# A change to a kernel

A Trainium2 kernel in raw Bass. Each change is traced through the code before it is run; then its result is given, and at the end why.

## The inputs

From the reference program:

~~~python
D_MODEL = 1024
BATCH = 1
SEQ = 512
DEPTH = 1
HEAD_DIM = 64
A_Q_HEADS = 8
A_KV_HEADS = 2
A_WINDOW = 128
B_GROUPS = ((128, 1), (512, 4), (2048, 16))
B_HEADS_PER_GROUP = 8
A_WIDTH = A_Q_HEADS * HEAD_DIM
B_WIDTH = B_HEADS_PER_GROUP * HEAD_DIM
N_BRANCHES = 2
N_BUCKETS = 32
MAX_DISTANCE = 1024
REL_HEADS = A_Q_HEADS + len(B_GROUPS) * B_HEADS_PER_GROUP
PROJ_SIZES = (A_WIDTH, A_KV_HEADS * HEAD_DIM, A_KV_HEADS * HEAD_DIM,
              len(B_GROUPS) * B_WIDTH, len(B_GROUPS) * B_WIDTH, len(B_GROUPS) * B_WIDTH,
              A_WIDTH, B_WIDTH, N_BRANCHES * D_MODEL)
IN_WIDTH = sum(PROJ_SIZES)
EPS = 1e-6
NEG_INF = -1e30
DEPTH_2 = 2
D_MIX = D_MODEL
A_HEADS = 4
A_WIDTH_2 = A_HEADS * HEAD_DIM
A_CHUNK = 128
B_HEADS = 8
B_DK = 64
B_DV = 64
B_WIDTH_2 = B_HEADS * B_DV
B_CONV = 4
B_CHUNK = 64
C_HEADS = 4
C_DK = 32
C_DV = 64
C_KEY = C_HEADS * C_DK
C_WIDTH = C_HEADS * C_DV
C_RANK = 16
C_TAU = 16.0
C_CHUNK = 64
D_FF = 2816
EPS_2 = 1e-5
def setup_inputs(seed=0):
    out = dict(first_inputs(seed))
    for name, value in second_inputs(seed + 1).items():
        if name != "x":
            out[name + "_2"] = value
    return out
def setup_inputs(seed=0):
    import zlib
    import numpy as np
    out = dict(_drawn_inputs(seed))
    spreads = {}
    factors = {'norm_gain': 8.0,
     'q_norm_a': 8.0,
     'k_norm_a': 8.0,
     'q_norm_b': 8.0,
     'k_norm_b': 8.0,
     'sink_a': 8.0,
     'b_merge': 8.0,
     'sgu_ln_g_2': 8.0,
     'sgu_ln_b_2': 58.326,
     'sgu_b_2': 3.52,
     'gdn_norm_g_2': 2.719,
     'gla_gate_up_2': 3.661,
     'gla_gate_b_2': 8.0,
     'gla_norm_g_2': 5.053}
    for name, (base, spread) in spreads.items():
        noise = np.random.default_rng([zlib.crc32(name.encode()), seed]).standard_normal(out[name].shape)
        drawn = base * np.exp(spread * noise) if base else spread * noise
        out[name] = jnp.asarray(drawn.astype(out[name].dtype))
    for name, factor in factors.items():
        out[name] = (out[name] * factor).astype(out[name].dtype)
    return out
~~~

## The kernel

This version passes the check below. Parts that the changes do not touch are left out, as marked.

~~~python
from contextlib import ExitStack
import numpy as np
import concourse.bass as bass
from concourse import mybir
F32 = mybir.dt.float32
F32R = mybir.dt.float32r
ALU = mybir.AluOpType
ACT = mybir.ActivationFunctionType
AXX = mybir.AxisListType.X
P = 128
TOK = 512
D = 1024
KT = D // P
DFF = 2816
FT = DFF // P
LAYERS = 2
# ... lines 17 to 19 left out
CH = 64
NCH = TOK // CH
PAIRS = 4
UP = 2 * FT // 2
DOWN = 2 * KT
INP = 14
# ... lines 26 to 28 left out
OFF_IN = UP + DOWN
# ... lines 30 to 78 left out
    put("keep", np.tile((np.arange(TOK) % CH != 0)[None, :], (P, 1)))
# ... lines 80 to 90 left out
CONST_AT, CONSTS = const_columns()
NC = CONSTS.shape[1]
PK_LN, PK_CONV, PK_GN, PK_LAN, PK_ALOG, PK_DT, PK_GB, PK_UP = 0, 48, 96, 97, 98, 99, 100, 104
NPK = 232
SG_G, SG_B, SG_BS, SG_W = 0, 256, 512, 768
# ... lines 96 to 110 left out
def program(nc, stream, pk, sg, consts, consts2, rel, p1, x_in, out):
    base = BASE
    with ExitStack() as ctx:
        scr_t = nc.dram_tensor("bias_rows", (4, P, 8, 512), F32)
# ... lines 115 to 138 left out
        pkt = sb("pkt", 196 + NC * 4 / K1 + 0.03125, [P, NPK])
# ... lines 140 to 147 left out
        tmp = sb("tmp", 168, [P, 6, TOK])
        zs = sb("zs", 180, [P, PAIRS, TOK])
        rows = sb("rows", 188, [P, TOK])
        gam = sb("gam", 190, [P, TOK])
# ... lines 152 to 158 left out
        nega = sb("nega", 192.875, [P, 8])
        state = sb("state", 193, [P, 2, PAIRS, CH])
        unew = sb("unew", 195, [P, PAIRS, CH])
        au = sb("au", 144, [P, 2, TOK])
        av = sb("av", 148, [P, 4, 256])
        cqk = sb("cqk", 152, [P, 2, TOK])
        cr = sb("cr", 156, [P, 2, TOK])
        cv = sb("cv", 160, [P, 4, 256])
        sgp = sb("sgp", 136, [P, NSG])
        bcum = sb("bcum", 164, [P, TOK])
        la = sb("la", 166, [P, TOK])
# ... lines 170 to 173 left out
        stat = sb("stat", 132, [P, 4, 6])
        mv = sb("mv", 132.125, [P, 4, 2])
        sgt = sb("sgt", 132.25, [P, 4])
        gtA = sb("gtA", 132.5, [P, NCH])
        cols = sb("cols", 206.25, [P, 8])
        ps = nc.alloc_psum_tensor("ps", [P, 8, TOK], F32)
# ... lines 180 to 183 left out
        sgw = sgp[:, SG_W:SG_W + 512].rearrange("p (h i) -> p h i", i=P)
# ... lines 185 to 210 left out
        def C(name, *shape):
            a, w = CONST_AT[name]
            v = cst[:, a:a + w]
            return v
# ... lines 215 to 220 left out
        def chunks(v):
            return v.rearrange("p (c t) -> p c t", t=CH)
        landed = [sem("landed0"), sem("landed1")]
        evac = [sem("evac0"), sem("evac1")]
# ... lines 225 to 227 left out
        def n_evac(l, p, off):
            n = (min(off, OFF_DN1) + (max(off - OFF_IN, 0) if off <= OFF_DN2 else OFF_DN2 - OFF_IN)) // 2
            if p:
                n += max(min(off, OFF_IN) - OFF_DN1, 0) // 2 + max(off - OFF_DN2, 0) // 2
            return l * (E0_PER + p * 2 * KT) + BASE_E + n
        def c_no(l, off):
            return l * PER + base + off
        BASE_E = base // 2
        E0_PER = (OFF_DN1 + OFF_DN2 - OFF_IN) // 2
        N_CHUNKS = base + LAYERS * PER + 2
# ... lines 238 to 292 stand in the diff
                            t = 2 * q + k
                            sh = 3 - tap
                            if tap == 2:
# ... lines 296 to 298 left out
                            y = qkv[:, t, sh:TOK]
                            m += 1
                            c = PK_CONV + 4 * t + tap
# ... lines 302 to 333 stand in the diff
                nc.vector.scalar_tensor_tensor(out=tiles[t], in0=tiles[t], scalar=factors[t], in1=tmp[:, 4 + t % 2, :],
                                               op0=ALU.mult, op1=ALU.mult).then_inc(s["hn_d"], 1)
                if then:
                    dve.wait_ge(s["hn_d"], n + 1)
                    then(t)
        HN = 8 + 2 + 4 + 0
        def qk_tiles():
            return [qkv[:, t, :] for t in range(8)]
        def o_tiles():
            return [oT[:, pr, :] for pr in range(PAIRS)]
        def oA_tiles():
            return [oA[:, a, :] for a in range(2)]
# ... lines 346 to 362 stand in the diff
                    mm = te.matmul(ps[64 * (c % 2):64 * (c % 2) + 64, h, (c // 2) * CH:(c // 2 + 1) * CH],
                                   tmp[32 * h:32 * h + 32, 1, c * CH:(c + 1) * CH],
                                   cqk[32 * h:32 * h + 32, 0, c * CH:(c + 1) * CH], start=True, stop=True)
            mm.then_inc(s["ga_ps2"], 1)
            pe.wait_ge(s["ga_dve"], l * 16 + 7)
            for t in range(4):
                mm = te.transpose(ps[:, 5, t * P:(t + 1) * P], cqk[:, 1, t * P:(t + 1) * P], C("ident"))
            mm.then_inc(s["ga_ps2"], 1)
            pe.wait_ge(s["ga_act2"], l * 1 + 1)
            pe.wait_ge(s["sg_dve"], l * 16 + 16)
            pe.sem_inc(s["apart_pe"], 1)
            for c in range(NCH):
                b, t = 64 * (c % 2), c // 2
                for h in range(4):
                    mm = te.matmul(ps[32 * h:32 * h + 32, 6 + c % 2, t * CH:(t + 1) * CH], kdA[b:b + 64, t, 32 * h:32 * h + 32],
                                   cv[b:b + 64, t, 64 * h:64 * h + 64], start=True, stop=True)
            mm.then_inc(s["ga_ps2"], 1)
            pe.wait_ge(s["ga_dve"], l * 16 + 16)
# ... lines 381 to 388 left out
            pe.wait_ge(s["hn_std"], l * 14 + 10)
            pe.sem_inc(s["apart_pe"], 1)
# ... lines 391 to 463 left out
            pe.sem_inc(s["apart_pe"], 1)
            HEADS = [(pr, b) for pr in range(PAIRS) for b in (0, 64)]
            for c in range(NCH):
                st = state[:, c % 2]
                pe.wait_ge(s["rc_st"], l * 9 + c + 1)
                pe.sem_inc(s["apart_pe"], 1)
                for pr, b in HEADS:
                    mm = te.matmul(ps[b:b + 64, 0, pr * CH:(pr + 1) * CH], nwT[b:b + 64, pr, c, :], st[b:b + 64, pr, :], start=True, stop=True)
                mm.then_inc(s["rc_u"], 1)
                pe.wait_ge(s["rc_un"], l * 8 + c + 1)
                pe.sem_inc(s["apart_pe"], 1)
                for pr, b in HEADS:
                    mm = te.matmul(ps[b:b + 64, 3, pr * CH:(pr + 1) * CH], kN[b:b + 64, pr, c, :], unew[b:b + 64, pr, :], start=True, stop=True)
                mm.then_inc(s["rc_ds"], 1)
                if c >= 2:
                    pe.wait_ge(s["rc_ov"], l * 8 + c - 1)
                    pe.sem_inc(s["apart_pe"], 1)
                for pr, b in HEADS:
                    dst = ps[b:b + 64, 1 + c % 2, pr * CH:(pr + 1) * CH]
                    te.matmul(dst, st[b:b + 64, pr, :], qT[b:b + 64, pr, c * CH:(c + 1) * CH], start=True, stop=False)
                    mm = te.matmul(dst, unew[b:b + 64, pr, :], pT[b:b + 64, pr, c, :], start=False, stop=True)
                mm.then_inc(s["rc_o"], 1)
            heads_norm_pe(pe, 4, hn + 10)
# ... lines 487 to 514 stand in the diff
            for a in range(2):
                for b in range(2):
                    ac.activation(oA[:, a, :].rearrange("p (t b i) -> p b t i", b=2, i=CH)[:, b], ps[:, 2 * a + b, 0:256].rearrange("p (t i) -> p t i", i=CH),
                                  ACT.Copy).then_inc(s["ga_o"], 1)
            act.wait_ge(s["ga_o"], l * 4 + 4)
            heads_norm_act(act, oA_tiles(), hn + 8, 1.0, eps_col("eps2"))
            ac.activation(gam[0:8, :], rows[0:8, :], ACT.Sigmoid).then_inc(s["gt_act"], 1)
            mix_hi(l, act, ((0, au[:, 0, :], "mixA", 1), (1, au[:, 1, :], "mixA", 2), (6, cr[:, 0, :], "mixC", 1), (7, cr[:, 1, :], "mixC", 2)), 0)
            act.wait_ge(s["tok_ps"], l * 2 + 1)
            ac.activation(kN[:, :, :, :], ps[:, 0:4, :].rearrange("p a (c t) -> p a c t", t=CH), ACT.Copy).then_inc(s["tok_sb"], 1)
            for pr in range(PAIRS):
                b4, d0 = 4 * (pr % 2), l * 44 + pr * 11 + 1
                act.wait_ge(s["dp_dve"], d0 + 2)
                ac.activation(tmp[:, 1, :], ps[:, b4, :], ACT.Exp).then_inc(s["dp_act"], 1)
                act.wait_ge(s["dp_dve"], d0 + 3)
                ac.activation(tmp[:, 2, :], tmp[:, 2, :], ACT.Exp).then_inc(s["dp_act"], 1)
                act.wait_ge(s["dp_dve"], d0 + 4)
                ac.activation(tmp[:, 0, :], tmp[:, 0, :], ACT.Exp, scale=-1.0).then_inc(s["dp_act"], 1)
            act.wait_ge(s["dp_dve"], l * 44 + 45)
            ac.activation(gtot[:, :, :], glast[:, :, :], ACT.Exp).then_inc(s["kv_act"], 1)
            ac.activation(egN[:, :, :], gN[:, :, :], ACT.Exp).then_inc(s["kv_act"], 1)
            act.wait_ge(s["kv_dve"], l * 6 + 1)
            ac.activation(kdN[:, :, :], kdN[:, :, :], ACT.Exp).then_inc(s["kv_act"], 1)
            with act.Fori(0, 5) as lev:
                for pr in range(PAIRS):
                    act.wait_ge(s["lv_x"], l * 20 + lev * 4 + pr + 5)
                    act.wait_ge(s["lv_t"], l * 20 + lev * 4 + pr + 1)
                    ac.activation(Xb[:, pr, :, :], chunks(ps[:, pr, :]), ACT.Copy).then_inc(s["lv_act"], 1)
            act.wait_ge(s["wu_ps"], l * 2 + 1)
            ac.activation(nwT[:, :, :, :], ps[:, 0:4, :].rearrange("p a (c t) -> p a c t", t=CH), ACT.Copy, scale=-1.0).then_inc(s["wu_sb"], 1)
# ... lines 545 to 549 left out
            heads_norm_act(act, o_tiles(), hn + 10, 1.0, eps_col("eps2"))
# ... lines 551 to 555 left out
        def mix_rest(l, pool, tiles, n0):
            for m, (k, src) in enumerate(tiles):
                pool.wait_ge(s["mix_hi"], l * 8 + n0 + m + 1)
                nc.gpsimd.tensor_tensor(xl[:, k, :], src, xh[:, k, :].bitcast(F32), ALU.subtract).then_inc(s["mix_lo"], 1)
        def mixer_pool(l, pool):
            gp = nc.gpsimd
            pool.wait_ge(s["sgp_in"], l * 16 + 16)
            gp.tensor_tensor(sgw, sgw, C("upper128").unsqueeze(1).to_broadcast([P, 4, P]), ALU.mult).then_inc(s["sg_pool"], 1)
            pool.wait_ge(s["sg_dve"], l * 16 + 13)
            gp.tensor_tensor(av[:, :, :], av[:, :, :], sgp[:, SG_G:SG_G + 256].unsqueeze(1).to_broadcast([P, 4, 256]), ALU.mult).then_inc(s["sg_pool"], 1)
            pool.wait_ge(s["sg_pool"], l * 3 + 2)
            gp.tensor_tensor(av[:, :, :], av[:, :, :], sgp[:, SG_B:SG_B + 256].unsqueeze(1).to_broadcast([P, 4, 256]), ALU.add).then_inc(s["sg_pool"], 1)
            mix_rest(l, pool, ((0, au[:, 0, :]), (1, au[:, 1, :]), (6, cr[:, 0, :]), (7, cr[:, 1, :])), 0)
            for pr in range(PAIRS):
# ... lines 570 to 572 left out
                gp.tensor_tensor(pT[:, pr], pT[:, pr], bc(C("upper64")), ALU.mult).then_inc(s["dp_pool"], 1)
                pool.wait_ge(s["dp_act"], l * 12 + pr * 3 + 2)
                pool.wait_ge(s["dp_pool"], p0)
                gp.tensor_tensor(chunks(tmp[:, 3, :]), chunks(tmp[:, 2, :]), bc(C("strict64")), ALU.mult).then_inc(s["dp_pool"], 1)
                pool.wait_ge(s["dp_dve"], d0 + 8)
                gp.tensor_tensor(chunks(tmp[:, 5, :]), LT[:, pr], bc(C("upT1")), ALU.mult).then_inc(s["dp_pool"], 1)
                pool.wait_ge(s["dp_pool"], p0 + 3)
                gp.tensor_tensor(TT[:, pr], bc(C("eye64")), chunks(tmp[:, 5, :]), ALU.subtract).then_inc(s["dp_pool"], 1)
                pool.wait_ge(s["dp_dve"], d0 + 10)
                gp.tensor_tensor(chunks(tmp[:, 4, :]), chunks(tmp[:, 4, :]), bc(C("low1")), ALU.mult).then_inc(s["dp_pool"], 1)
                pool.wait_ge(s["dp_pool"], p0 + 5)
                gp.tensor_tensor(Tm[:, pr], bc(C("eye64")), chunks(tmp[:, 4, :]), ALU.subtract).then_inc(s["dp_pool"], 1)
            a0 = CONST_AT["upT2"][0]
            with pool.Fori(0, 5) as lev:
                for pr in range(PAIRS):
                    pool.wait_ge(s["lv_x"], l * 20 + lev * 4 + pr + 1)
                    pool.sem_inc(s["apart_pool"], 1)
                    gp.tensor_tensor(chunks(tmp[:, pr, :]), LT[:, pr], bc(cst[:, bass.ds(lev * 64 + a0, 64)]), ALU.mult).then_inc(s["lv_pool"], 1)
            mix_rest(l, pool, [(2 + pr, oT[:, pr, :]) for pr in range(PAIRS)], 4)
        def mixer_dve(l, dve):
# ... lines 593 to 644 stand in the diff
            dve.wait_ge(s["ga_ps2"], l * 4 + 1)
            up4 = C("upper64").unsqueeze(1).to_broadcast([P, 16, CH])
            for h in range(4):
                ve.tensor_tensor(pA[:, h], ps[:, h, 0:256].rearrange("p (t i) -> p t i", i=CH), up4[:, 0:4, :], ALU.mult).then_inc(*((s["ga_dve"], 1) if h == 3 else (s["ga_pA"], 1)))
            dve.wait_ge(s["ga_ps2"], l * 4 + 3)
            for c in range(NCH - 1):
                ve.scalar_tensor_tensor(out=stA[:, c + 1, :], in0=stA[:, c, :], scalar=gtA[:, c:c + 1], in1=ps[:, 6 + c % 2, (c // 2) * CH:(c // 2 + 1) * CH],
                                        op0=ALU.mult, op1=ALU.add).then_inc(s["ga_dve"], 1)
                dve.wait_ge(s["ga_dve"], a0 + 9 + c)
            ve.memset(state[:, 0], 0.0).then_inc(s["rc_st"], 1)
            ve.memset(nega[0:1, 1:2], 0.0).then_inc(s["ga_dve"], 1)
            def gate(a):
                ve.tensor_tensor(cr[:, a, :], cr[:, a, :], oA[:, a, :], ALU.mult).then_inc(s["mixC"], 1)
            heads_norm_dve(dve, oA_tiles(), [pkt[:, PK_LAN:PK_LAN + 1]] * 2, hn + 8, gate)
# ... lines 659 to 665 left out
            for pr in range(PAIRS):
# ... lines 667 to 674 left out
                ve.tensor_tensor(chunks(tmp[:, 0, :]), R, col(gN[:, :, pr]), ALU.subtract).then_inc(s["dp_dve"], 1)
# ... lines 676 to 749 left out
        def block1_pool(pool):
# ... lines 751 to 761 left out
            for g in range(4):
                src = brow[0:8, g, :].unsqueeze(1).to_broadcast([8, P, 512])
                pool.dma_start(scr[g].rearrange("m h r -> h m r"), src).then_inc(s["b_scr"], 16)
            pool.wait_ge(s["b_scr"], 64)
            def toeplitz(g, dst, p0, n, m0, m, first):
                src = bass.AP(scr_t, g * P * 8 * 512 + first, [[8 * 512 - 1, n], [512, 8], [1, m]])
# ... lines 768 to 889 left out
        def block1_dve(dve, rest_chunk):
# ... lines 891 to 910 left out
            for gi, g in enumerate(ORDER):
                if gi:
                    dve.wait_ge(s["at_o"], 4 * gi)
                for kind in KINDS[g]:
                    p = n % 2
                    if kind[0] == "v":
# ... lines 917 to 919 left out
                        src = ps[:, 2 * p:2 * p + 2, 0:2 * w].rearrange("p a (b c) -> p a b c", b=2)
# ... lines 921 to 1029 left out
        def block1_pe(pe):
            te = nc.tensor
# ... lines 1032 to 1178 left out
        def _(pool):
            gp = nc.gpsimd
            def hidden_rest(l, w, i):
                n = l * 22 + w * 11 + i + 1
                pool.wait_ge(s["h_hi"], n)
                gp.tensor_tensor(hl[:, bass.ds(i * 2, 2), :], hf[:, :, :], hh[:, bass.ds(i * 2, 2), :].bitcast(F32), ALU.subtract).then_inc(s["h_lo"], 1)
            def norm_rest(l, w):
                for k in range(0, KT, 2):
                    pool.wait_ge(s["ln_h"], l * 24 + w * 8 + k + 1)
                    pool.wait_ge(s["ln_x"], l * 24 + w * 8 + k + 1)
# ... lines 1189 to 1194 stand in the diff
                pool.dma_start(pkt[:, :], pk[bass.ds(l, 1)].rearrange("a p n -> (a p) n")).then_inc(s["par_in"], 16)
                with pool.Fori(0, UP // 2) as i:
                    hidden_rest(l, 0, i)
# ... lines 1198 to 1205 left out
        def _(act):
# ... lines 1207 to 1211 left out
            def up(l, w, i, off):
                n = c_no(l, off) + i * 2
                act.wait_ge(s["used"], n + 1)
                act.wait_ge(evac[1], n_evac(l, 1, off) + i)
                ac.activation(sg_t[:, :, :], ps[:, 0:2, :], ACT.Silu).then_inc(evac[0], 1)
                round_chunk(n + 2, 0)
                act.wait_ge(evac[1], n_evac(l, 1, off) + i + 1)
                ac.activation(hh[:, bass.ds(i * 2, 2), :], hf[:, :, :], ACT.Copy).then_inc(s["h_hi"], 1)
                round_chunk(n + 3, 1)
            def norm(l, w):
                for k in range(KT):
# ... lines 1223 to 1225 left out
                    ac.activation(sq[:, k % 2, :], x[:, k, :], ACT.Square).then_inc(s["ln_sq"], 1)
                act.wait_ge(s["ln_var"], l * 24 + w * 8 + 8)
                ac.activation(std[:, :], ps[:, 5, :], ACT.Ln, bias=eps_col("eps_ln")).then_inc(s["ln_std"], 1)
# ... lines 1229 to 1262 left out
        def _(dve):
            ve = nc.vector
            def rest_chunk(n, p):
                dve.wait_ge(s["hi_done"], n + 1)
                ve.tensor_tensor(wl[:, p, :], raw[:, p, :], wh[:, p, :].bitcast(F32), ALU.subtract).then_inc(s["lo_done"], 1)
            def up(l, w, i, off):
                n = c_no(l, off) + i * 2
# ... lines 1270 to 1276 stand in the diff
                for q in range(2):
                    f = i * 2 + q
                    n = c_no(l, off) + i * 4 + q * 2
# ... lines 1280 to 1282 left out
                    ve.scalar_tensor_tensor(out=xf, in0=ps[:, 2 * q, :], scalar=0.5 / ALPHA, in1=xf, op0=ALU.mult, op1=ALU.add).then_inc(evac[1], 1)
                    dve.wait_ge(evac[1], n_evac(l, 1, off) + f + 1)
                    dve.wait_ge(s["z_sum"], l * 27 + w * 9 + f + 1)
                    ve.tensor_tensor(zacc[:, :], zacc[:, :], xf, ALU.add).then_inc(s["z_sum"], 1)
                    rest_chunk(n + 3, 1)
            def norm(l, w):
                dve.wait_ge(s["ln_mean"], l * 3 + w + 1)
                for k in range(KT):
                    ve.tensor_tensor(x[:, k, :], x[:, k, :], ps[:, 4, :], ALU.subtract).then_inc(s["ln_zc"], 1)
                dve.wait_ge(s["ln_rs"], l * 3 + w + 1)
                for k in range(KT + 3):
                    if k < KT:
                        c = PK_LN + 16 * w + k
                        ve.scalar_tensor_tensor(out=zn[:, k, :], in0=x[:, k, :], scalar=pkt[:, c:c + 1], in1=rstd[:, :], op0=ALU.mult, op1=ALU.mult).then_inc(s["ln_t"], 1)
                    j = k - 2
                    if j > 0 and j % 2:
                        dve.wait_ge(s["ln_h"], l * 24 + w * 8 + j + 1)
                        dve.wait_ge(s["ln_x"], l * 24 + w * 8 + j + 1)
                        ve.tensor_tensor(xl[:, j, :], x[:, j, :], xh[:, j, :].bitcast(F32), ALU.subtract).then_inc(xr[1], 1)
            dve.memset(cols[:, 0:1], EPS2 / ALPHA ** 2).then_inc(s["eps"], 1)
            dve.memset(cols[:, 1:2], EPS2).then_inc(s["eps"], 1)
            dve.memset(cols[:, 2:3], EPS_L2).then_inc(s["eps"], 1)
            dve.memset(nega[:, :], 0.0).then_inc(s["eps"], 1)
            dve.wait_ge(s["eps"], 4)
            dve.sem_inc(s["dp_dve"], 1)
            dve.sem_inc(s["lv_dve"], 8)
# ... lines 1309 to 1340 left out
        def _(pe):
            te = nc.tensor
# ... lines 1343 to 1357 left out
            def chunk_t(l, off, i, p, cols=256, order=range(KT), ready=None):
                n = c_no(l, off) + i
                pe.wait_ge(s["lo_done"], n + 1)
                if ready:
                    for m, k in enumerate(order):
                        ready(k)
                        for j in range(cols // P):
                            cs = slice(k * cols + j * P, k * cols + (j + 1) * P)
                            for a, (w, r) in enumerate(((wh, xh), (wh, xl), (wl, xh))):
                                mm = te.matmul(ps[:, 2 * p + j, :], w[:, p, cs], r[:, k, :], start=(m == 0 and a == 0), stop=(m == KT - 1 and a == 2))
                    mm.then_inc(s["used"], 1)
                    return
                for j in range(cols // P):
                    mm = accumulate(ps[:, 2 * p + j, :], range(KT),
                                    lambda w, k: w[:, p, k * cols + j * P:k * cols + (j + 1) * P],
                                    lambda k: xh[:, k, :], lambda k: xl[:, k, :], True, True)
                mm.then_inc(s["used"], 1)
# ... lines 1375 to 1384 left out
            def up(l, w, i, off, ready=None):
                for p in range(2):
                    pe.wait_ge(evac[p], n_evac(l, p, off) + i)
# ... lines 1388 to 1390 left out
            def down(l, w, i, off):
                for q in range(2):
                    pe.wait_ge(evac[1], n_evac(l, 1, off) + i * 2 + q - (1 if q else 1))
# ... lines 1394 to 1399 left out
            def norm(l, w):
                pe.wait_ge(s["z_sum"], l * 27 + w * 9 + 9)
                te.matmul(ps[:, 4, :], C("feat_mean"), zacc[:, :], start=True, stop=True).then_inc(s["ln_mean"], 1)
                for k in range(KT):
                    pe.wait_ge(s["ln_sq"], l * 24 + w * 8 + k + 1)
                    te.matmul(ps[:, 5, :], C("feat_mean"), sq[:, k % 2, :], start=(k == 0), stop=(k == KT - 1)).then_inc(s["ln_var"], 1)
            pe.wait_ge(s["c_in"], 16)
            pe.wait_ge(s["c2_in"], 16)
            pe.sem_inc(s["lv_x"], 4)
            pe.sem_inc(s["lv_t"], 4)
            block1_pe(pe)
            with pe.Fori(0, LAYERS) as l:
# ... lines 1412 to 1418 stand in the diff
                with pe.Fori(0, KT // 2) as i:
                    down(l, 0, i, OFF_DN1)
                norm(l, 0)
                in_products_pe(l, pe, chunk_t, chunk_n, normed(l, 1))
                mixer_pe(l, pe)
                for j in range(OUTP):
                    pe.wait_ge(evac[j % 2], n_evac(l, j % 2, OFF_OUT) + j // 2)
                    order = (0, 1, 6, 7, 2, 3, 4, 5)
                    chunk_t(l, OFF_OUT, j, j % 2, order=order,
                            ready=None if j else lambda k: pe.wait_ge(s["mix_lo"], l * 8 + order.index(k) + 1))
                norm(l, 1)
# ... lines 1430 to 1436 stand in the diff
                with pe.Fori(0, KT // 2) as i:
                    down(l, 1, i, OFF_DN2)
                norm(l, 2)
def blocks(w, cols):
    k, n = w.shape
    return w.reshape(k // P, P, n // cols, cols).transpose(2, 1, 0, 3).reshape(n // cols, P, k // P * cols)
def pad(c):
    out = np.zeros(c.shape[:2] + (2048,), c.dtype)
    out[:, :, :c.shape[2]] = c
    return out
def up_chunks(w1, w3):
    return np.stack([blocks(w1, 256), blocks(w3, 256)], 1).reshape(-1, P, 2048)
def down_chunks(w2):
    b = w2.reshape(2, FT // 2, P, KT, P).transpose(3, 0, 2, 1, 4).reshape(2 * KT, P, FT // 2 * P)
    return pad(b)
def layer_chunks(a, l):
    w = a["w_in_2"][l]
    small = np.zeros((D, P), w.dtype)
# ... lines 1455 to 1462 stand in the diff
    pk = np.zeros((P, NPK), np.float32)
    for w, (g, b) in enumerate((("ln1_g_2", "ln1_b_2"), ("ln2_g_2", "ln2_b_2"), ("ln3_g_2", "ln3_b_2"))):
# ... lines 1465 to 1469 left out
    pk[32:40, PK_ALOG] = a["gdn_a_log_2"][l]
    pk[32:40, PK_DT] = a["gdn_dt_bias_2"][l]
    pk[:, PK_GB] = a["gla_gate_b_2"][l]
    pk[64:80, PK_UP:PK_UP + P] = a["gla_gate_up_2"][l]
# ... lines 1474 to 1507 left out
def lay_out(a):
# ... lines 1509 to 1512 left out
    small = [layer_params(a, l) for l in range(LAYERS)]
# ... lines 1514 to 1534 left out
~~~

## The check

Each version is built for the chip and then run in the instruction-level simulator with its race detector on. The run must end, and the outputs must be finite and agree with the reference within bounds. A version can fail by a data race, a semaphore race, a deadlock, NaN or inf, wrong values, a read of memory that it has not written, or a refusal by the build. The simulator fills memory that was never written with NaN and refuses most reads of bytes that still belong to an earlier tile.

## Change 1, to the kernel above

~~~diff
--- before.py
+++ after.py
@@ -238,55 +238,102 @@
         def eps_col(name):
             k = ("eps_ln", "eps2", "eps_l2").index(name)
             return cols[:, k:k + 1]
+        IN_ROWS, IN_CQK, IN_CV, IN_AU, IN_AV, IN_CR, IN_Z = range(6, 13)
         def in_products_pe(l, pe, chunk_t, chunk_n, ready):
+            te = nc.tensor
             for j in range(INP):
                 pe.wait_ge(evac[j % 2], n_evac(l, j % 2, OFF_IN) + j // 2)
-                if j in (1, 6):
+                if j in (IN_CV, IN_AV):
                     chunk_n(l, OFF_IN, j, j % 2)
                 else:
-                    chunk_t(l, OFF_IN, j, j % 2, 128 if j == 7 else 256, ready=None if j else ready)
+                    chunk_t(l, OFF_IN, j, j % 2, 128 if j == IN_ROWS else 256, ready=None if j else ready)
+                if 2 <= j < 6:
+                    heads_norm_pe(pe, 2, l * 14 + 2 * (j - 2), first=(j == 2))
+                if j == IN_CQK:
+                    pe.wait_ge(evac[0], n_evac(l, 0, OFF_IN) + IN_ROWS // 2 + 1)
+                    te.matmul(ps[:, 4, :], pkt[64:80, PK_UP:PK_UP + P], rows[64:80, :], start=True, stop=True).then_inc(s["ga_ps"], 1)
+                if j == IN_Z:
+                    pe.wait_ge(s["sg_pool"], l * 3 + 3)
+                    for a in range(2):
+                        for t in range(4):
+                            for b in range(2):
+                                h = 2 * a + b
+                                mm = te.matmul(ps[64 * b:64 * b + 64, 6 + a, t * P:(t + 1) * P], av[:, t, 64 * h:64 * h + 64],
+                                               sgw[:, h, :], start=True, stop=True)
+                        mm.then_inc(s["sg_ps"], 1)
         def in_products_act(l, act, round_chunk):
             ac = nc.scalar
-            into = {0: (au, ACT.Gelu_apprx_tanh), 1: (av, ACT.Gelu_apprx_tanh), 2: (zs[:, 0:2, :], ACT.Silu),
-                    3: (zs[:, 2:4, :], ACT.Silu), 5: (cr, ACT.Silu)}
+            into = {IN_AU: (au, ACT.Gelu_apprx_tanh), IN_AV: (av, ACT.Gelu_apprx_tanh), IN_Z: (zs[:, 0:2, :], ACT.Silu),
+                    IN_Z + 1: (zs[:, 2:4, :], ACT.Silu), IN_CR: (cr, ACT.Silu)}
             for j in range(INP):
                 p = j % 2
                 n = c_no(l, OFF_IN) + j
                 act.wait_ge(s["used"], n + 1)
                 if j in into:
                     dst, fn = into[j]
-                    if j == 1:
-                        src = ps[:, 2:4, :].rearrange("p a (b c) -> p (a b) c", b=2)
+                    if j == IN_AV:
+                        src = ps[:, 2 * p:2 * p + 2, :].rearrange("p a (b c) -> p (a b) c", b=2)
                     else:
                         src = ps[:, 2 * p:2 * p + 2, :]
                     ac.activation(dst[:, :, :], src, fn).then_inc(evac[p], 1)
-                if j >= 8:
-                    q = j - 8
+                if j < 6:
                     for k in range(2):
-                        t = 2 * q + k
+                        t = 2 * j + k
                         ac.activation(qkv[:, t, :], ps[:, 2 * p + k, :], ACT.Copy, scale=pkt[:, PK_CONV + 4 * t + 3:PK_CONV + 4 * t + 4]).then_inc(s["conv_a"], 1)
                 round_chunk(n + 2, p)
-                if j >= 9:
-                    conv_silu(l, act, j - 9)
-            conv_silu(l, act, 5)
+                if 1 <= j <= 6:
+                    conv_silu(l, act, j - 1)
+                if 1 <= j < 5:
+                    act.wait_ge(s["conv_s"], l * 6 + j)
+                    norm_squares(act, qk_tiles()[2 * j - 2:2 * j], l * 14 + 2 * (j - 1), first=(j == 1))
+                if 2 <= j < 6:
+                    norm_roots(act, 2, l * 14 + 2 * (j - 2), 64.0, eps_col("eps_l2"), first=(j == 2))
+                if j == IN_CQK:
+                    gates_act(l, act)
+                if j == IN_AU:
+                    act.wait_ge(s["ga_dve"], l * 16 + 3)
+                    ac.activation(tmp[:, 0, :], bcum[:, :], ACT.Exp, scale=1 / 16).then_inc(s["ga_act"], 1)
+                    ac.activation(tmp[:, 1, :], bcum[:, :], ACT.Exp, scale=-1 / 16).then_inc(s["ga_act"], 1)
+                    ac.activation(gtA[:, :], chunks(bcum[:, :])[:, :, 63], ACT.Exp, scale=1 / 16).then_inc(s["ga_act"], 1)
+                    act.wait_ge(s["ga_dve"], l * 16 + 4)
+                    ac.activation(tmp[:, 2, :], tmp[:, 2, :], ACT.Exp, scale=1 / 16).then_inc(s["ga_act"], 1)
+                if j == IN_CR:
+                    act.wait_ge(s["sg_dve"], l * 16 + 8)
+                    ac.activation(sgt[:, :], mv[:, :, 1], ACT.Sqrt, bias=eps_col("eps2")).then_inc(s["sg_act"], 1)
+        def gates_act(l, act):
+            ac = nc.scalar
+            act.wait_ge(s["ga_ps"], l + 1)
+            ac.activation(la[:, :], ps[:, 4, :], ACT.Abs, bias=pkt[:, PK_GB:PK_GB + 1]).then_inc(s["ga_act"], 1)
+            act.wait_ge(evac[0], n_evac(l, 0, OFF_IN) + IN_ROWS // 2 + 1)
+            ac.activation(tmp[32:40, 3, :], rows[32:40, :], ACT.Abs, bias=pkt[32:40, PK_DT:PK_DT + 1]).then_inc(s["gt_act"], 1)
+            act.wait_ge(s["ga_act"], l * 7 + 1)
+            ac.activation(la[:, :], la[:, :], ACT.Exp, scale=-1.0).then_inc(s["ga_act"], 1)
+            act.wait_ge(s["gt_act"], l * 5 + 1)
+            ac.activation(tmp[32:40, 3, :], tmp[32:40, 3, :], ACT.Exp, scale=-1.0).then_inc(s["gt_act"], 1)
+            ac.activation(nega[32:40, 0:1], pkt[32:40, PK_ALOG:PK_ALOG + 1], ACT.Exp).then_inc(s["gt_act"], 1)
+            act.wait_ge(s["ga_act"], l * 7 + 2)
+            ac.activation(la[:, :], la[:, :], ACT.Ln, bias=1.0).then_inc(s["ga_act"], 1)
+            act.wait_ge(s["gt_act"], l * 5 + 2)
+            ac.activation(tmp[32:40, 3, :], tmp[32:40, 3, :], ACT.Ln, bias=1.0).then_inc(s["gt_act"], 1)
         def conv_silu(l, act, q):
-            act.wait_ge(evac[q % 2], n_evac(l, q % 2, OFF_IN) + (q + 8) // 2 + 1)
+            act.wait_ge(evac[q % 2], n_evac(l, q % 2, OFF_IN) + q // 2 + 1)
             nc.scalar.activation(qkv[:, 2 * q:2 * q + 2, :], qkv[:, 2 * q:2 * q + 2, :], ACT.Silu).then_inc(s["conv_s"], 1)
         def in_products_dve(l, dve, rest_chunk):
             ve = nc.vector
             for j in range(INP):
                 p = j % 2
                 n = c_no(l, OFF_IN) + j
-                if j in (4, 6, 7):
+                if j in (IN_ROWS, IN_CQK, IN_CV):
                     dve.wait_ge(s["used"], n + 1)
-                    if j == 4:
-                        ve.tensor_copy(cqk[:, :, :], ps[:, 0:2, :]).then_inc(evac[p], 1)
-                    if j == 6:
-                        ve.tensor_copy(cv[:, :, :], ps[:, 0:2, :].rearrange("p a (b c) -> p (a b) c", b=2)).then_inc(evac[p], 1)
-                    if j == 7:
-                        ve.tensor_copy(rows[:, :], ps[:, 2, :]).then_inc(evac[p], 1)
-                if j >= 8:
-                    q = j - 8
+                    banks = ps[:, 2 * p:2 * p + 2, :]
+                    if j == IN_CQK:
+                        ve.tensor_copy(cqk[:, :, :], banks).then_inc(evac[p], 1)
+                    if j == IN_CV:
+                        ve.tensor_copy(cv[:, :, :], banks.rearrange("p a (b c) -> p (a b) c", b=2)).then_inc(evac[p], 1)
+                    if j == IN_ROWS:
+                        ve.tensor_copy(rows[:, :], ps[:, 2 * p, :]).then_inc(evac[p], 1)
+                if j < 6:
+                    q = j
                     m = 0
                     for tap in (2, 1, 0):
                         for k in range(2):
@@ -302,32 +349,88 @@
                             ve.scalar_tensor_tensor(out=y, in0=ps[:, 2 * p + k, 0:TOK - sh], scalar=pkt[:, c:c + 1], in1=y,
                                                     op0=ALU.mult, op1=ALU.add).then_inc(*((s["conv_d"], 1) if m < 6 else (evac[p], 1)))
                 rest_chunk(n + 2, p)
-        def heads_norm_act(act, tiles, n0, scale, eps, first=False):
-            ac = nc.scalar
+                if 2 <= j < 6:
+                    q = j - 2
+                    heads_norm_dve(dve, qk_tiles()[2 * q:2 * q + 2], [0.125 if q < 2 else 1.0] * 2, l * 14 + 2 * q, first=(q == 0))
+                if j == IN_CV:
+                    gates_dve(l, dve)
+                if j == IN_AU:
+                    decayed_qk(l, dve)
+                if j == IN_CR:
+                    spatial_norm(l, dve)
+        def gates_dve(l, dve):
+            ve = nc.vector
+            a0 = l * 16
+            dve.wait_ge(s["ga_act"], l * 7 + 3)
+            ve.tensor_scalar(bcum[:, :], ps[:, 4, :], pkt[:, PK_GB:PK_GB + 1], 0.0, ALU.add, ALU.min).then_inc(s["ga_dve"], 1)
+            dve.wait_ge(s["ga_dve"], a0 + 1)
+            ve.tensor_tensor(la[:, :], bcum[:, :], la[:, :], ALU.subtract).then_inc(s["ga_dve"], 1)
+            dve.wait_ge(s["ga_dve"], a0 + 2)
+            ve.tensor_tensor_scan(bcum[:, :], C("keep"), la[:, :], 0.0, ALU.mult, ALU.add).then_inc(s["ga_dve"], 1)
+            dve.wait_ge(s["ga_dve"], a0 + 3)
+            ve.tensor_tensor(chunks(tmp[:, 2, :]), chunks(bcum[:, :])[:, :, 63].unsqueeze(2).to_broadcast([P, NCH, CH]), chunks(bcum[:, :]),
+                             ALU.subtract).then_inc(s["ga_dve"], 1)
+            dve.wait_ge(s["gt_act"], l * 5 + 4)
+            ve.tensor_scalar(rows[32:40, :], rows[32:40, :], pkt[32:40, PK_DT:PK_DT + 1], 0.0, ALU.add, ALU.max).then_inc(s["gt_dve"], 1)
+            dve.wait_ge(s["gt_dve"], l * 4 + 1)
+            ve.tensor_tensor(rows[32:40, :], rows[32:40, :], tmp[32:40, 3, :], ALU.add).then_inc(s["gt_dve"], 1)
+            dve.wait_ge(s["gt_dve"], l * 4 + 2)
+            ve.tensor_scalar(rows[32:40, :], rows[32:40, :], nega[32:40, 0:1], -1.0, ALU.mult, ALU.mult).then_inc(s["gt_dve"], 1)
+            dve.wait_ge(s["gt_dve"], l * 4 + 3)
+            ve.tensor_tensor_scan(gam[32:40, :], C("keep")[32:40, :], rows[32:40, :], 0.0, ALU.mult, ALU.add).then_inc(s["gt_dve"], 1)
+        def decayed_qk(l, dve):
+            ve = nc.vector
+            a0 = l * 16
+            dve.wait_ge(s["ga_act"], l * 7 + 5)
+            ve.scalar_tensor_tensor(out=cqk[:, 0, :], in0=cqk[:, 0, :], scalar=32.0 ** -0.5, in1=tmp[:, 0, :], op0=ALU.mult, op1=ALU.mult).then_inc(s["ga_dve"], 1)
+            ve.tensor_tensor(tmp[:, 1, :], tmp[:, 1, :], cqk[:, 1, :], ALU.mult).then_inc(s["ga_dve"], 1)
+            dve.wait_ge(s["ga_act"], l * 7 + 7)
+            dve.wait_ge(s["ga_dve"], a0 + 6)
+            ve.tensor_tensor(cqk[:, 1, :], cqk[:, 1, :], tmp[:, 2, :], ALU.mult).then_inc(s["ga_dve"], 1)
+        def spatial_norm(l, dve):
+            ve = nc.vector
+            g0 = l * 16
+            dve.wait_ge(evac[0], n_evac(l, 0, OFF_IN) + IN_AV // 2 + 1)
+            for t in range(4):
+                ve.bn_stats(stat[:, t, :], av[:, t, :]).then_inc(s["sg_dve"], 1)
+            for t in range(4):
+                dve.wait_ge(s["sg_dve"], g0 + t + 1)
+                dve.sem_inc(s["apart_dve"], 1)
+                ve.bn_aggr(mv[:, t, :], stat[:, t, :]).then_inc(s["sg_dve"], 1)
+            dve.wait_ge(s["sg_act"], l + 1)
+            ve.reciprocal(sgt[:, :], sgt[:, :]).then_inc(s["sg_dve"], 1)
+            dve.wait_ge(s["sg_dve"], g0 + 9)
+            for t in range(4):
+                ve.tensor_scalar(av[:, t, :], av[:, t, :], mv[:, t, 0:1], sgt[:, t:t + 1], ALU.subtract, ALU.mult).then_inc(s["sg_dve"], 1)
+        def norm_squares(act, tiles, n0, first=False, t0=0):
+            for t, tile in enumerate(tiles):
+                if not first:
+                    act.wait_ge(s["hn_ps"], n0 + t - 1)
+                nc.scalar.activation(tmp[:, (t0 + t) % 2, :], tile, ACT.Square).then_inc(s["hn_sq"], 1)
+        def norm_roots(act, tiles, n0, scale, eps, first=False, t0=0):
+            for t in range(tiles):
+                act.wait_ge(s["hn_ps"], n0 + t + 1)
+                if not first:
+                    act.wait_ge(s["hn_rc"], n0 + t - 1)
+                nc.scalar.activation(tmp[:, 2 + (t0 + t) % 2, :], ps[:, 6 + (t0 + t) % 2, :], ACT.Sqrt, scale=scale, bias=eps).then_inc(s["hn_std"], 1)
+        def heads_norm_act(act, tiles, n0, scale, eps):
             for t in range(len(tiles) + 1):
                 if t < len(tiles):
-                    n = n0 + t
-                    if t or not first:
-                        act.wait_ge(s["hn_ps"], n - 1)
-                    ac.activation(tmp[:, t % 2, :], tiles[t], ACT.Square).then_inc(s["hn_sq"], 1)
+                    norm_squares(act, tiles[t:t + 1], n0 + t, t0=t)
                 if t:
-                    n = n0 + t - 1
-                    act.wait_ge(s["hn_ps"], n + 1)
-                    if t > 1 or not first:
-                        act.wait_ge(s["hn_rc"], n - 1)
-                    ac.activation(tmp[:, 2 + (t - 1) % 2, :], ps[:, 6 + (t - 1) % 2, :], ACT.Sqrt, scale=scale, bias=eps).then_inc(s["hn_std"], 1)
+                    norm_roots(act, 1, n0 + t - 1, scale, eps, t0=t - 1)
         def heads_norm_pe(pe, n_tiles, n0, first=False):
             for t in range(n_tiles):
                 n = n0 + t
                 pe.wait_ge(s["hn_sq"], n + 1)
-                if t or not first:
+                if not first:
                     pe.wait_ge(s["hn_std"], n - 1)
                 nc.tensor.matmul(ps[:, 6 + t % 2, :], C("head_mean"), tmp[:, t % 2, :], start=True, stop=True).then_inc(s["hn_ps"], 1)
-        def heads_norm_dve(dve, tiles, factors, n0, then=None):
+        def heads_norm_dve(dve, tiles, factors, n0, then=None, first=False):
             for t in range(len(tiles)):
                 n = n0 + t
                 dve.wait_ge(s["hn_std"], n + 1)
-                if t >= 2:
+                if not first:
                     dve.wait_ge(s["hn_d"], n - 1)
                 nc.vector.reciprocal(tmp[:, 4 + t % 2, :], tmp[:, 2 + t % 2, :]).then_inc(s["hn_rc"], 1)
                 dve.wait_ge(s["hn_rc"], n + 1)
@@ -346,17 +449,8 @@
         def mixer_pe(l, pe):
             te = nc.tensor
             hn = l * 14
-            heads_norm_pe(pe, 8, hn, first=True)
-            pe.wait_ge(evac[1], n_evac(l, 1, OFF_IN) + 4)
-            te.matmul(ps[:, 4, :], pkt[64:80, PK_UP:PK_UP + P], rows[64:80, :], start=True, stop=True).then_inc(s["ga_ps"], 1)
-            pe.wait_ge(s["sg_pool"], l * 3 + 3)
-            for a in range(2):
-                for t in range(4):
-                    for b in range(2):
-                        h = 2 * a + b
-                        mm = te.matmul(ps[64 * b:64 * b + 64, 6 + a, t * P:(t + 1) * P], av[:, t, 64 * h:64 * h + 64],
-                                       sgw[:, h, :], start=True, stop=True)
-                mm.then_inc(s["sg_ps"], 1)
+            for p in range(2):
+                pe.wait_ge(evac[p], n_evac(l, p, OFF_IN) + INP // 2)
             pe.wait_ge(s["ga_dve"], l * 16 + 6)
             for c in range(NCH):
                 for h in range(4):
@@ -487,28 +581,6 @@
         def mixer_act(l, act):
             ac = nc.scalar
             hn = l * 14
-            heads_norm_act(act, qk_tiles(), hn, 64.0, eps_col("eps_l2"), first=True)
-            act.wait_ge(s["sg_dve"], l * 16 + 8)
-            ac.activation(sgt[:, :], mv[:, :, 1], ACT.Sqrt, bias=eps_col("eps2")).then_inc(s["sg_act"], 1)
-            act.wait_ge(s["ga_ps"], l + 1)
-            ac.activation(la[:, :], ps[:, 4, :], ACT.Abs, bias=pkt[:, PK_GB:PK_GB + 1]).then_inc(s["ga_act"], 1)
-            act.wait_ge(evac[1], n_evac(l, 1, OFF_IN) + 4)
-            ac.activation(tmp[32:40, 3, :], rows[32:40, :], ACT.Abs, bias=pkt[32:40, PK_DT:PK_DT + 1]).then_inc(s["gt_act"], 1)
-            act.wait_ge(s["ga_act"], l * 7 + 1)
-            ac.activation(la[:, :], la[:, :], ACT.Exp, scale=-1.0).then_inc(s["ga_act"], 1)
-            act.wait_ge(s["gt_act"], l * 5 + 1)
-            ac.activation(tmp[32:40, 3, :], tmp[32:40, 3, :], ACT.Exp, scale=-1.0).then_inc(s["gt_act"], 1)
-            ac.activation(nega[32:40, 0:1], pkt[32:40, PK_ALOG:PK_ALOG + 1], ACT.Exp).then_inc(s["gt_act"], 1)
-            act.wait_ge(s["ga_act"], l * 7 + 2)
-            ac.activation(la[:, :], la[:, :], ACT.Ln, bias=1.0).then_inc(s["ga_act"], 1)
-            act.wait_ge(s["gt_act"], l * 5 + 2)
-            ac.activation(tmp[32:40, 3, :], tmp[32:40, 3, :], ACT.Ln, bias=1.0).then_inc(s["gt_act"], 1)
-            act.wait_ge(s["ga_dve"], l * 16 + 3)
-            ac.activation(tmp[:, 0, :], bcum[:, :], ACT.Exp, scale=1 / 16).then_inc(s["ga_act"], 1)
-            ac.activation(tmp[:, 1, :], bcum[:, :], ACT.Exp, scale=-1 / 16).then_inc(s["ga_act"], 1)
-            ac.activation(gtA[:, :], chunks(bcum[:, :])[:, :, 63], ACT.Exp, scale=1 / 16).then_inc(s["ga_act"], 1)
-            act.wait_ge(s["ga_dve"], l * 16 + 4)
-            ac.activation(tmp[:, 2, :], tmp[:, 2, :], ACT.Exp, scale=1 / 16).then_inc(s["ga_act"], 1)
             act.wait_ge(s["ga_ps2"], l * 4 + 2)
             ac.activation(kdA[:, :, :].rearrange("p a b -> p (a b)"), ps[:, 5, :], ACT.Copy).then_inc(s["ga_act2"], 1)
             act.wait_ge(s["ga_ps2"], l * 4 + 4)
@@ -593,52 +665,13 @@
             ve = nc.vector
             hn = l * 14
             g0 = l * 16
-            dve.wait_ge(s["conv_s"], l * 6 + 6)
-            heads_norm_dve(dve, qk_tiles(), [0.125] * 4 + [1.0] * 4, hn)
-            dve.wait_ge(evac[1], n_evac(l, 1, OFF_IN) + 1)
-            for t in range(4):
-                ve.bn_stats(stat[:, t, :], av[:, t, :]).then_inc(s["sg_dve"], 1)
-            for t in range(4):
-                dve.wait_ge(s["sg_dve"], g0 + t + 1)
-                dve.sem_inc(s["apart_dve"], 1)
-                ve.bn_aggr(mv[:, t, :], stat[:, t, :]).then_inc(s["sg_dve"], 1)
-            dve.wait_ge(s["sg_act"], l + 1)
-            ve.reciprocal(sgt[:, :], sgt[:, :]).then_inc(s["sg_dve"], 1)
-            dve.wait_ge(s["sg_dve"], g0 + 9)
-            for t in range(4):
-                ve.tensor_scalar(av[:, t, :], av[:, t, :], mv[:, t, 0:1], sgt[:, t:t + 1], ALU.subtract, ALU.mult).then_inc(s["sg_dve"], 1)
             a0 = l * 16
-            dve.wait_ge(s["ga_act"], l * 7 + 3)
-            ve.tensor_scalar(bcum[:, :], ps[:, 4, :], pkt[:, PK_GB:PK_GB + 1], 0.0, ALU.add, ALU.min).then_inc(s["ga_dve"], 1)
-            dve.wait_ge(s["ga_dve"], a0 + 1)
-            ve.tensor_tensor(la[:, :], bcum[:, :], la[:, :], ALU.subtract).then_inc(s["ga_dve"], 1)
-            dve.wait_ge(s["ga_dve"], a0 + 2)
-            ve.tensor_tensor_scan(bcum[:, :], C("keep"), la[:, :], 0.0, ALU.mult, ALU.add).then_inc(s["ga_dve"], 1)
-            dve.wait_ge(s["ga_dve"], a0 + 3)
-            ve.tensor_tensor(chunks(tmp[:, 2, :]), chunks(bcum[:, :])[:, :, 63].unsqueeze(2).to_broadcast([P, NCH, CH]), chunks(bcum[:, :]),
-                             ALU.subtract).then_inc(s["ga_dve"], 1)
-            dve.wait_ge(s["ga_act"], l * 7 + 5)
-            ve.scalar_tensor_tensor(out=cqk[:, 0, :], in0=cqk[:, 0, :], scalar=32.0 ** -0.5, in1=tmp[:, 0, :], op0=ALU.mult, op1=ALU.mult).then_inc(s["ga_dve"], 1)
-            ve.tensor_tensor(tmp[:, 1, :], tmp[:, 1, :], cqk[:, 1, :], ALU.mult).then_inc(s["ga_dve"], 1)
-            dve.wait_ge(s["ga_act"], l * 7 + 7)
-            dve.wait_ge(s["ga_dve"], a0 + 6)
-            ve.tensor_tensor(cqk[:, 1, :], cqk[:, 1, :], tmp[:, 2, :], ALU.mult).then_inc(s["ga_dve"], 1)
-            dve.wait_ge(s["gt_act"], l * 5 + 4)
-            ve.tensor_scalar(rows[32:40, :], rows[32:40, :], pkt[32:40, PK_DT:PK_DT + 1], 0.0, ALU.add, ALU.max).then_inc(s["gt_dve"], 1)
-            dve.wait_ge(s["gt_dve"], l * 4 + 1)
-            ve.tensor_tensor(rows[32:40, :], rows[32:40, :], tmp[32:40, 3, :], ALU.add).then_inc(s["gt_dve"], 1)
-            dve.wait_ge(s["gt_dve"], l * 4 + 2)
-            ve.tensor_scalar(rows[32:40, :], rows[32:40, :], nega[32:40, 0:1], -1.0, ALU.mult, ALU.mult).then_inc(s["gt_dve"], 1)
-            dve.wait_ge(s["gt_dve"], l * 4 + 3)
-            ve.tensor_tensor_scan(gam[32:40, :], C("keep")[32:40, :], rows[32:40, :], 0.0, ALU.mult, ALU.add).then_inc(s["gt_dve"], 1)
             for a in range(2):
                 dve.wait_ge(s["sg_ps"], l * 2 + a + 1)
                 z4 = ps[:, 6 + a, :].rearrange("p (t i) -> p t i", i=P)
                 bs = sgp[:, SG_BS + a * P:SG_BS + (a + 1) * P].unsqueeze(1).to_broadcast([P, 4, P])
                 ve.tensor_tensor(z4, z4, bs, ALU.add).then_inc(s["sg_dve"], 1)
                 dve.wait_ge(s["sg_dve"], g0 + 14 + a)
-                if a == 0:
-                    pass
                 ve.tensor_tensor(au[:, a, :], au[:, a, :], ps[:, 6 + a, :], ALU.mult).then_inc(s["mixA"], 1)
             dve.wait_ge(s["mixA"], l * 2 + 2)
             ve.memset(stA[:, 0, :], 0.0).then_inc(s["sg_dve"], 1)
@@ -1189,6 +1222,7 @@
                     gp.tensor_tensor(xl[:, k, :], x[:, k, :], xh[:, k, :].bitcast(F32), ALU.subtract).then_inc(xr[0], 1)
             block1_pool(pool)
             pool.sem_inc(s["dp_pool"], 1)
+            pool.sem_inc(s["h_lo"], 1)
             with pool.Fori(0, LAYERS) as l:
                 for r in range(2):
                     pool.wait_ge(xr[r], l * 12 + 4)
@@ -1270,7 +1304,7 @@
                 rest_chunk(n + 2, 0)
                 dve.wait_ge(s["used"], n + 2)
                 dve.wait_ge(evac[0], n_evac(l, 0, off) + i + 1)
-                dve.wait_ge(s["h_lo"], l * 22 + w * 11 + i)
+                dve.wait_ge(s["h_lo"], l * 22 + w * 11 + i + 1)
                 ve.tensor_tensor(hf[:, :, :], ps[:, 2:4, :], sg_t[:, :, :], ALU.mult).then_inc(evac[1], 1)
                 rest_chunk(n + 3, 1)
             def down(l, w, i, off):
@@ -1412,7 +1446,7 @@
                 up(l, 0, 0, OFF_UP1, normed(l, 0))
                 with pe.Fori(1, UP // 2) as i:
                     up(l, 0, i, OFF_UP1)
-                pe.wait_ge(s["h_lo"], l * 22 + 11)
+                pe.wait_ge(s["h_lo"], l * 22 + 12)
                 pe.wait_ge(evac[0], n_evac(l, 0, OFF_DN1))
                 pe.wait_ge(evac[1], n_evac(l, 1, OFF_DN1))
                 pe.sem_inc(s["apart_pe"], 1)
@@ -1430,7 +1464,7 @@
                 up(l, 1, 0, OFF_UP2, normed(l, 2))
                 with pe.Fori(1, UP // 2) as i:
                     up(l, 1, i, OFF_UP2)
-                pe.wait_ge(s["h_lo"], l * 22 + 22)
+                pe.wait_ge(s["h_lo"], l * 22 + 23)
                 pe.wait_ge(evac[0], n_evac(l, 0, OFF_DN2))
                 pe.wait_ge(evac[1], n_evac(l, 1, OFF_DN2))
                 pe.sem_inc(s["apart_pe"], 1)
@@ -1455,8 +1489,8 @@
     small[:, 64:80] = w[:, 3344:3360]
     small[:, 32:40] = w[:, 2568:2576]
     small[:, 0:8] = w[:, 2560:2568]
-    order = [blocks(w[:, c:c + 256], 256) for c in (0, 256, 2048, 2304, 2576, 3088, 2832)]
-    order += [pad(blocks(small, P))] + [blocks(w[:, 512 + 256 * q:768 + 256 * q], 256) for q in range(6)]
+    order = [blocks(w[:, c:c + 256], 256) for c in (512, 768, 1024, 1280, 1536, 1792)]
+    order += [pad(blocks(small, P))] + [blocks(w[:, c:c + 256], 256) for c in (2576, 2832, 0, 256, 3088, 2048, 2304)]
     return [up_chunks(a["ffn1_w1_2"][l], a["ffn1_w3_2"][l]), down_chunks(a["ffn1_w2_2"][l])] + order + [
         blocks(a["w_out_2"][l], 256), up_chunks(a["ffn2_w1_2"][l], a["ffn2_w3_2"][l]), down_chunks(a["ffn2_w2_2"][l])]
 def layer_params(a, l):
~~~

### Trace

1. Hunks in order.
- Constants `IN_ROWS..IN_Z` = 6..12. Products now run qkv (0-5), rows 6, cqk 7, cv 8, au 9, av 10, cr 11, z 12 and 13.
- PE: head-norm matmuls (banks 6, 7), the gate matmul (bank 4) and the spatial matmuls (banks 6, 7) move between chunks.
- ACT: squares, roots, gate chain, decay exponentials and the `sgt` root move into the product loop (`tmp`, `la`, `gtA`, `nega`, `sgt`).
- DVE: `gates_dve`, `decayed_qk`, `spatial_norm` and per-pair head norms move in.
- Norm helpers are split, with `first` and `t0`.
- `mixer_pe` gains two `evac` waits of +7. `mixer_act` and `mixer_dve` lose the moved blocks.
- `h_lo` gets one extra increment, and its waits rise by one.
- The weight chunk order changes.

2. Does the host order match? Chunks 0-5 take columns 512..1792, chunk 6 is `pad(blocks(small, P))`, then 2576 (cqk), 2832 (cv), 0 (au), 256 (av), 3088 (cr), 2048 and 2304 (z). Each column base is the one its destination had before. Fourteen entries equal `INP`. The rows chunk uses 128 columns at p=0, writes bank 0, and is read from `ps[:, 2 * p, :]`, bank 0. The av source now follows p, banks 0-1. cv also sits at p=0. The body of `chunk_n` is left out; it receives `j % 2` as before.

3. `evac` counts. p=0 increments in order: 0, 2, 4 (DVE conv), 6 rows, 8 cv, 10 av (ACT), 12 z (ACT). p=1: 1, 3, 5, 7 cqk (DVE), 9 au, 11 cr, 13 z (ACT). That is seven each. Can two engines' increments meet one wait out of order? Chunk j's increment follows `used` for j, and PE issued chunk j only after `evac[j % 2]` covered j-2, so they are serial. `conv_silu(5)` waits +3 on p=1: chunks 1, 3, 5. Rows waits +4 on p=0: chunks 0, 2, 4, 6. av waits 10//2+1 = 6: chunk 10. The counts are right.

4. Head-norm pipeline, l=0. ACT j=1: `conv_silu(0)`, wait `conv_s` 1, squares of tiles 0, 1 give `hn_sq` 2. PE j=2: after chunk 2 it waits `hn_sq` 1, 2 and writes banks 6, 7. ACT j=2: squares of tile 2 wait `hn_ps` 1, so matmul 0 has finished with `tmp[:,0]`; tile 3 waits 2. Roots 0, 1 follow, with no `hn_rc` wait. DVE j=2: reciprocal and scale.
Middle, j=3: PE matmul 2 waits `hn_std` 1, so bank 6 is read; ACT root 2 waits `hn_rc` 1. Last, j=5: PE tiles 6, 7 need `hn_sq` 8 (ACT j=4) and `hn_std` 5, 6 (ACT j=4); roots give `hn_std` 8. Four pairs make eight, so the mixer's hn+8 still fits.

5. Can that loop stall? ACT j waits on DVE's conv j-1, on PE's pair j-2 and on DVE's reciprocals of pair j-3. DVE j's `rest_chunk(n + 2)` needs `round_chunk`, which ACT issues before all of those waits. DVE j-1's norm waits for roots of ACT j-1. Every dependence points to an earlier trip or an earlier instruction of the same trip; no cycle appears.

6. Does `gates_act` overwrite `tmp[32:40,3,:]` while DVE reads it as the root of tile 7? ACT first waits for `evac[0]` +4, the rows copy at DVE j=6. DVE issued that after tile 7's reciprocal, and after waiting `hn_rc` for it. The overwrite is ordered. `tmp[:,0]` and `tmp[:,1]` at j=9 follow ACT's own `hn_ps` 8 wait at j=5. DVE itself finished reading `tmp[:,2]` before rewriting it.

7. Gates. PE j=7 waits rows, writes bank 4, `ga_ps` 1. ACT j=7 gives `ga_act` 1-3 and `gt_act` 1-4. DVE j=8 waits `ga_act` 3, so ACT's read of bank 4 is over; it gives `ga_dve` 1-4 and, after `gt_act` 4, the scan into `gam`. ACT j=9 waits `ga_dve` 3 and 4, giving `ga_act` 4-7. DVE j=9 waits 5 and 7, giving `ga_dve` 5-7. The cqk copy of j=7 is complete because chunk 9's `used`, which ACT j=9 waited for, followed `evac[1]` of chunk 7. DVE j=8 needs `hi_done` from ACT j=8, which holds no new wait. Closed, with totals 7, 5 and 16 per layer unchanged.

8. Spatial part. DVE j=11 waits av, makes `sg_dve` 1-8; ACT j=11 waits 8 after its `round_chunk`, so DVE's `rest_chunk` is fed first. `sg_dve` 9-13 follow; Pool waits 13 and reaches `sg_pool` 3; PE at j=12, with chunk 12 already issued, waits 3. Would PE overwrite bank 6 or 7 before roots 6, 7 read them? DVE waited `hn_std` 8 long before `sg_dve` 13, and that chains through Pool to PE. Pool's issue order between norm and `mixer_pool`, and the issuer of `sgp`, are left out; the printed waits put nothing of PE's later work before them.

9. PSUM after products. `mixer_pe` waits both `evac` to +7 before ga matmuls write banks 0-3, which covers the z activations. DVE's `z4` waits `sg_ps` 1 and 2. Kd matmuls into 6, 7 wait `sg_dve` 16. The Trainium skill makes the bank per quadrant the unit of collision between engines; each handover here has a wait.

10. Removed waits: `conv_s` +6 on DVE. Its q, k tiles are now covered by `hn_std`, which follows the square of the activated tile. v tiles are activated on ACT at j=5 and 6, and later readers wait on later ACT increments (`hn_std` +10, for PE); the Trainium skill calls ScalarE's queue strict FIFO. The old +4 rows waits are replaced by step 3's counts; the old `evac[1]` +1 wait for av becomes `evac[0]` +6.

11. Early bytes: do `tmp` (168-180), `bcum`, `la` and `gtA` still hold earlier data during products? Chunk 0's `ready` consumes all xh, xl, so the norm's scratch is finished before ACT writes `tmp` after chunk 1. The rounding buffers `raw`, `wh` and `wl` were already live alongside `tmp` in the old mixer, since chunk n+2 was prefetched past j=12 and 13. The addresses of `hh`, `hl` and the norm's scratch are left out.

12. `h_lo`: one `pool.sem_inc` before the layers, then DVE's wait i becomes i+1, PE's 11 becomes 12 and 22 becomes 23. Trip 0 needs the one increment, which Pool issues after block 1; trip 1 needs 2, hence the first real subtraction; l=1, w=1, i=10 needs 22+11+11 = 44, that is 43 real ones. Same meaning.

13. Mixer head norms: for hn+8, `hn_d` >= 7, `hn_rc` >= 7 and `hn_ps` >= 7 are all met by the eight earlier. `norm_squares(..., t0=t)` keeps buffer parity.

14. No fault was found. The riskiest new access is ACT's write of `tmp[32:40,3,:]` at j=7, closed by the rows wait on `evac[0]`. The remaining doubt is in left-out addresses and waits. The forecast is a pass.

Verdict before the run: it passes the check (chance of passing: 80 in 100).

### Result

The version passed the check.

## Why change 1 passed

A near version failed with a data race:

~~~text
PsumBankConflict: PSUM bank conflict (core 0): PE WRITE(ps) and the earlier Activation READ(ps) both use PSUM bank 0, partitions 0-31, and nothing orders them: the earlier instruction is Activation instruction #460 and engine PE is only synchronized with Activation instructions through #459.
Prior Instruction I-1896 : ACT Activation wait:S[used]>=R[Activation_tmp_1893] out=[dt.float32@zs_74_set:[[2048, 128], [1, 1024]]] in=[dt.float32@ps_set:[[4096, 128], [1, 1024]], 0, 1, 0] func=ActivationFunctionType.Silu  update:S[evac0]++1
[cut]
~~~

From that version to this one:

~~~diff
--- before.py
+++ after.py
@@ -450,4 +450,6 @@
             te = nc.tensor
             hn = l * 14
+            for p in range(2):
+                pe.wait_ge(evac[p], n_evac(l, p, OFF_IN) + INP // 2)
             pe.wait_ge(s["ga_dve"], l * 16 + 6)
             for c in range(NCH):
~~~

The near version broke at the entry to `mixer_pe`. With the new chunk order, the last readers of banks 0-3 are ACT's z activations: chunk 12 reads banks 0-1 and chunk 13 reads banks 2-3. The score matmuls then write `ps[..., h, ...]` for h 0 to 3.

The near version had only `pe.wait_ge(s["ga_dve"], l * 16 + 6)` there. DVE raises that in `decayed_qk` at chunk 9, before either z activation. PE's last product waits were +6 on each `evac`, covering chunks 10 and 11. The message fits: ACT #460 is a Silu from bank 0 into the start of `zs`, updating `evac0`, so chunk 12. PE was synchronized through #459 only. The message cuts the PE instruction; it is likely the score matmul at c=0, h=0.

The added `pe.wait_ge(evac[p], n_evac(l, p, OFF_IN) + INP // 2)` asks for seven increments per parity, so both z reads are finished first.

In the earlier kernel chunks 12 and 13 were convolutions. `conv_silu` waited for their `evac` (+7), and PE's first head norm waited on `hn_sq`, raised later on ACT.

The rule is the message's, and the Trainium skill's PSUM page agrees: engines sharing a bank and quadrant must be ordered by software.

On a chip. No chip run of this version is shown, and a pass in the simulator leaves that open.

The trace in hindsight. The forecast was right. Step 9 decided it: "`mixer_pe` waits both `evac` to +7 before ga matmuls write banks 0-3, which covers the z activations". Step 3's seven increments per parity support it. 

Step 14 named the `tmp[32:40,3,:]` write as the riskiest access, whereas the near run shows that the order of the bank handover depended on the two added lines.

Step 11 rested partly on left-out addresses and `normed`; step 8 left Pool's order and the issuer of `sgp` open. The passing run settles both for the simulator only.

To carry over. When the order of products sharing PSUM banks changes, find which engine now reads each bank last and check that the next writer's wait counts that read; a wait that used to cover it indirectly may now be raised earlier.
